# A change to a kernel

A Trainium2 kernel in Tile. Each change is traced through the code before it is run; then its result is given, and at the end why.

## The inputs

From the reference program:

~~~python
D_MODEL = 1024
BATCH = 1
SEQ = 256
DEPTH = 1
CHUNK = 64
A_HEADS = 8
A_LATENT = 128
IDX_HEADS = 8
IDX_DIM = 64
TOPK_KEYS_MAX = 256
A_QBLOCK = 64
REL_BUCKETS = 32
REL_MAX_DIST = 128
SSM_D_INNER = 1024
SSM_HEADDIM = 64
SSM_HEADS = SSM_D_INNER // SSM_HEADDIM
SSM_GROUPS = 4
SSM_STATE = 128
SSM_CONV = 4
SSM_CONV_DIM = SSM_D_INNER + 2 * SSM_GROUPS * SSM_STATE
DT_MIN = 0.001
DT_MAX = 0.1
N_EXPERTS = 32
TOPK_EXPERTS = 4
D_FF_EXPERT = D_MODEL
SWIGLU_LIMIT = 7.0
SWIGLU_ALPHA = 1.702
MOE_BLOCK = 256
DEEPNORM_ALPHA = (2.0 * DEPTH) ** 0.25
DEEPNORM_BETA = (8.0 * DEPTH) ** -0.25
LN_EPS = 1e-5
IN_SPLITS = (A_HEADS * A_LATENT, A_LATENT, IDX_HEADS * IDX_DIM, IDX_DIM, IDX_HEADS,
             SSM_D_INNER, SSM_CONV_DIM, SSM_HEADS, D_MODEL, D_MODEL)
D_IN_PROJ = sum(IN_SPLITS)
kernel_name = "hybrid_dsa_ssd_moe_streaming_block"
~~~

The reference program's inputs, by name, type and shape:

~~~text
x: float32 [1, 256, 1024]
c: float32 [1, 1024]
w_mod: float32 [1, 1024, 6144]
b_mod: float32 [1, 6144]
w_in: float32 [1, 1024, 6872]
kv_norm_w: float32 [1, 128]
idx_k_norm_w: float32 [1, 64]
idx_k_norm_b: float32 [1, 64]
rel_bias: float32 [32, 8]
conv_w: float32 [1, 4, 2048]
conv_b: float32 [1, 2048]
dt_bias: float32 [1, 16]
a_log: float32 [1, 16]
d_skip: float32 [1, 16]
ssm_norm_w: float32 [1, 1024]
w_proj_a: float32 [1, 1024, 1024]
w_proj_b: float32 [1, 1024, 1024]
w_out: float32 [1, 1024, 1024]
ln1_g: float32 [1, 1024]
ln1_b: float32 [1, 1024]
w_router: float32 [1, 1024, 32]
b_router: float32 [1, 32]
w1: float32 [1, 32, 1024, 2048]
b1: float32 [1, 32, 2048]
w2: float32 [1, 32, 1024, 1024]
b2: float32 [1, 32, 1024]
ln2_g: float32 [1, 1024]
ln2_b: float32 [1, 1024]
~~~

## The kernel

This version passes the check below. Parts that the changes do not touch are left out, as marked.

~~~python
import math
from contextlib import ExitStack
import numpy as np
import concourse.bass as bass
import concourse.tile as tile
from concourse import mybir
from concourse._compat import with_exitstack
F32 = mybir.dt.float32
F32R = mybir.dt.float32r
BF = mybir.dt.bfloat16
I32 = mybir.dt.int32
AF = mybir.ActivationFunctionType
OP = mybir.AluOpType
AX = mybir.AxisListType
PSUM = bass.MemoryType.PSUM
P = 128
D = 1024
S = 256
KD = 8
NH = 8
NE = 32
EPS = 1e-5
SWIGLU_LIMIT = 7.0
SWIGLU_ALPHA = 1.702
ALPHA = 2.0 ** 0.25
BIG = 1e30
GONE = -3e38
C_Q, C_KV, C_IQ, C_IK, C_Z, C_XBC, C_DT, C_GA, C_GB = 0, 1024, 1152, 1664, 1736, 2760, 4808, 4824, 5848
UNIT = 2048
RING_A = 4
RING_B = 9
RING_C = 4
EARLY = 4
F1 = F2 = F3 = F5 = 1
F4 = 2
F6 = 0
F7 = 1
F8 = 1
F9 = ()
DQ = 2
UG = (1, 3, 5)
SPL = 0
HW = {1: 2, 2: 2, 3: 2, 4: 6}
WARM = [0, 4, 16, 8, 1]
NA = 512
NB = 768
MARK = 0
MSB = (1, 3, 5, 6, 7)
MSZ = (0, 1, 2)
MSF = (1, 2, 3, 4, 5)
MSG = (0, 1, 2)
W512 = 5
T = 32
M = 64
FULL = 160
LATE = 2
def shape_constants():
    p = np.arange(P)
    f32 = np.float32
    ident = np.eye(P, dtype=f32)
# ... lines 61 to 67 stand in the diff
    adm = np.zeros((P, S), f32)
    adm[:64, 192:] = -BIG
    cst = np.concatenate([ident, trs, iota, fold, tri, tgt, adm, mask3], axis=1).astype(f32)
    rel = np.arange(384) - 255
    half, max_exact = 16, 8
    n = np.abs(rel)
    large = np.full(n.shape, max_exact, np.int64)
    for b in range(1, 9):
        large = np.where(n.astype(np.float64) ** 2 >= 64.0 * 2.0 ** b, max_exact + b, large)
    large = np.minimum(large, half - 1)
    bucket = (rel > 0) * half + np.where(n < max_exact, n, large)
    oh = (np.arange(32)[:, None] == bucket[None, :]).astype(f32)
    return {"cst": np.ascontiguousarray(cst), "t5": np.ascontiguousarray(oh)}
@with_exitstack
def kernel_body(ctx, tc, A, out, dbg=None):
    nc = tc.nc
    mm = nc.tensor.matmul
    tr = nc.tensor.transpose
    act = nc.scalar.activation
    V = nc.vector
    G = nc.gpsimd
    def dump(name, ap):
        if dbg is not None and (dbg is True or name in dbg):
            t = nc.dram_tensor("dbg_" + name, ap.shape, ap.dtype, kind="ExternalOutput").ap()
            nc.sync.dma_start(t, ap)
    def flat(ap):
        return ap.rearrange("p a b -> p (a b)")
    const = ctx.enter_context(tc.tile_pool(name="const", bufs=1))
    ring_a = ctx.enter_context(tc.tile_pool(name="ring_a", bufs=1))
    ring_b = ctx.enter_context(tc.tile_pool(name="ring_b", bufs=1))
    dram = ctx.enter_context(tc.tile_pool(name="dram", bufs=1, space=bass.MemoryType.DRAM))
    mstack = ExitStack()
    mgp = mstack.enter_context(tc.tile_pool(name="mgp", bufs=1, side="right"))
    fstack = ExitStack()
    fp = fstack.enter_context(tc.tile_pool(name="front", bufs=1))
    ps = fstack.enter_context(tc.tile_pool(name="fps", bufs=1, space=PSUM))
    def ring_tile():
        return ring_a.tile([P, UNIT], F32, name="wa", bufs=RING_A)
    last_ins, last_slab = [None], []
    def load_rows(src, tile_fn=ring_tile):
        r, n = src.shape[0] // P, src.shape[1]
        v = tile_fn()[:, :r * n].rearrange("p (a n) -> p a n", n=n)
        last_ins[0] = nc.sync.dma_start(v, src.rearrange("(a p) n -> p a n", p=P)).ins.name
        return v
    def bcast_rows(src, parts):
        n = src.shape[-1]
        return src.rearrange("(o n) -> o n", o=1).to_broadcast([parts, n])
# ... lines 115 to 128 stand in the diff
    b1s = const.tile([96, 2048], BF, name="b1s")
    mod_d = dram.tile([3, 4, 512], F32, name="mod_d")
    epst = const.tile([P, 1], F32, name="epst")
    V.memset(epst, EPS)
    identb = const.tile([P, P], BF, name="identb")
    V.tensor_copy(identb, ident)
    zb = const.tile([P, P], BF, name="zb")
    G.memset(zb, 0.0)
    onesb = const.tile([P, P], BF, name="onesb")
    G.memset(onesb, 1.0)
    def cut(k):
        return slice(k * P, (k + 1) * P)
    def ln_stats(pool, src, n):
        nch = (n + 511) // 512
        st = pool.tile([P, nch, 6], F32, name="ln_st", bufs=2)
        for i in range(nch):
            V.bn_stats(out=st[:, i, :], in_=src[:, i * 512:min(n, (i + 1) * 512)])
        mv = pool.tile([P, 4], F32, name="ln_mv", bufs=4)
        V.bn_aggr(out=mv[:, 0:2], in_=st)
        act(mv[:, 2:3], mv[:, 1:2], AF.Sqrt, bias=epst)
        V.reciprocal(out=mv[:, 3:4], in_=mv[:, 2:3])
        return mv[:, 0:1], mv[:, 3:4]
    def b8f(nm, dt=F32):
        return ring_b.tile([P, UNIT], dt, name=nm, tag="wb", bufs=RING_B)
    def b8(nm, dt=F32):
        return b8f(nm, dt).rearrange("p (k s) -> p k s", k=KD)
    def w512(nm):
        return fp.tile([P, 512], F32, name=nm, tag="w512", bufs=W512)
    def w256(nm):
        return fp.tile([P, S], F32, name=nm, tag="w256", bufs=4)
    def pj():
        return ps.tile([P, 512], F32, name="pj", bufs=3)
    def pm():
        return ps.tile([P, 512], F32, name="pm", bufs=3)
    def ptr():
        return ps.tile([P, 512], F32, name="ptr", bufs=2)
    ones = fp.tile([P, P], F32, name="ones")
    G.memset(ones, 1.0)
    crow = w512("crow")[0:8, 0:P]
    nc.scalar.dma_start(crow, A["c"].rearrange("o (a b) -> (o a) b", b=P))
    prmT = fp.tile([P, 104], F32, name="prmT")
    cT = fp.tile([P, KD], F32, name="cT")
# ... lines 171 to 184 left out
    def mod_step_v(part, k):
# ... lines 186 to 194 left out
        if k == KD - 1:
# ... lines 196 to 199 left out
    def mod_step(part, k, w=None):
# ... lines 201 to 203 left out
        for j in range(4):
            mm(mps[part][32 * j:32 * j + 32, :], lhsT=cT[:, k:k + 1].to_broadcast([P, 32]),
               rhs=w[:, 0, j * 512:(j + 1) * 512], start=(k == 0), stop=(k == KD - 1), skip_group_check=True)
    def mod_done(part):
        mrow = bms.pop()
        V.tensor_tensor(mrow, mps[part], mrow, op=OP.add)
# ... lines 210 to 231 left out
    def mod_half_step(o, q, w, dq=0):
        for a in range(2):
            k = 2 * q + a
            for i in range(2):
                j = 2 * a + i
                mm(o[32 * j:32 * j + 32, :], lhsT=cT[:, k:k + 1].to_broadcast([P, 32]), rhs=w[:, a, i, :],
                   start=(q == (0 if a == 0 else dq)), stop=(q == 3), skip_group_check=True)
    def mod_half_done(h, o, bm):
        V.tensor_tensor(bm, o, bm, op=OP.add)
# ... lines 241 to 250 left out
    def warm(o, n, prev=None):
        for _ in range(n):
            i = mm(o, lhsT=zb, rhs=identb[:, None, :].to_broadcast([P, 4, P]), start=True, stop=True, skip_group_check=True)
# ... lines 254 to 261 left out
    def w_parts():
        return [mgp.tile([P, KD * P], F32R, name=nm, bufs=3) for nm in ("wh", "wl")]
# ... lines 264 to 268 left out
    def half_prod(t, h, parts, ns=(0, 1, 2)):
        wh, wl = parts
        for n, (w, u) in enumerate(((wh, uTh), (wh, uTl), (wl, uTh))):
            if n not in ns:
                continue
            for i in range(4):
                k = 4 * h + i
                for a in range(2):
                    mm(t[:, a * S:(a + 1) * S], lhsT=w[:, i, a * P:(a + 1) * P], rhs=u[:, k, :],
                       start=False, stop=(k == KD - 1 and n == 2), skip_group_check=True)
    xt = [pj(), pj(), pj(), pm()]
    for t in xt:
        mm(t, lhsT=zb, rhs=identb[:, None, :].to_broadcast([P, 4, P]), start=True, stop=False, skip_group_check=True)
    mwa = []
    for q in range(4):
        mwa.append(mod_half_load(0, q))
        if q < 2:
            nc.sync.dma_start(x_t[:, q, :], A["x"][0, q * P:(q + 1) * P, :])
    bmh = [mod_half_bias(0)]
    small = nc.sync.dma_start
# ... lines 289 to 299 left out
    x_load(0, 2)
    mwb = [mod_half_load(1, q) for q in range(2)]
    xn = b8f("xn").rearrange("p (a b) -> p a b", a=2)
    xnT = b8("xnT")
    for tt in range(2):
        mu, rs = ln_stats(fp, x_t[:, tt, :], D)
        V.tensor_scalar(xn[:, tt, :], x_t[:, tt, :], mu, rs, op0=OP.subtract, op1=OP.mult)
    def x_turn(kps):
        for kp in kps:
            t = ptr()
            for a in range(2):
                for tt in range(2):
                    k = 2 * kp + a
                    j = tr(t[:, a * S + tt * P:a * S + (tt + 1) * P], xn[:, tt, k * P:(k + 1) * P], ident)
            v = flat(xnT[:, 2 * kp:2 * kp + 2, :])
            if kp % 2:
                V.tensor_copy(v, t)
            else:
                act(v, t, AF.Copy)
        return j
    x_turn(range(2))
    wh0, wl0 = (v.rearrange("p (k m) -> p k m", k=4) for v in w_parts())
    act(wh0, xw[0, 0], AF.Copy)
    mod_half_done(0, mph, bmh[0])
    wik = b8f("wik")[:, 0:KD * 112].rearrange("p (k n) -> p k n", k=KD)
    G.memset(wik[:, :, 72:96], 0.0)
    dtb = fp.tile([P, 2], F32, name="dtb")
    relb = fp.tile([32, NH], F32, name="relb")
    t5 = b8f("t5")[0:32, 0:384]
    cst2 = fp.tile([P, 512], F32, name="cst2")
    cst3 = b8f("cst3")[:, 0:384]
    kvw = fp.tile([P, P], F32, name="kvw")
    ikw = fp.tile([P, 2, 64], F32, name="ikw")
    dskip = fp.tile([P, 8], F32, name="dskip")
    dsr = A["d_skip"][0].rearrange("(o b t) -> t o b", o=1, t=2)
    def small_a():
        small(wik[:, :, 0:72], w_in[:, C_IK:C_IK + 72].rearrange("(k p) n -> p k n", p=P))
        small(wik[:, :, 96:112], w_in[:, C_DT:C_DT + 16].rearrange("(k p) n -> p k n", p=P))
        small(dtb[96:112, 0:1], A["dt_bias"][0].rearrange("(a o) -> a o", o=1))
        small(dtb[96:112, 1:2], A["a_log"][0].rearrange("(a o) -> a o", o=1))
# ... lines 340 to 348 stand in the diff
        for hf in range(2):
            small(dskip[64 * hf:64 * hf + 64, :], dsr[hf].to_broadcast([64, 8]))
    tri = cst2[:, 0:128]
    tgt = cst2[:, 128:256]
    adm = cst2[:, 256:512]
    mask3 = cst3
    def split_w(src, m=P):
        wh, wl = (v[:, 0:KD * m].rearrange("p (k m) -> p k m", k=KD) for v in w_parts())
        spl_n[0] += 1
        split(src, wh, wl, G if spl_n[0] % 2 == 0 else V)
        return wh, wl
    def prod(o, src, xh, xl, m=P, parts=None):
        wh, wl = parts or split_w(src, m)
        for k in range(KD):
            for i, (a, b) in enumerate(((wh, xh), (wh, xl), (wl, xh))):
                mm(o, lhsT=a[:, k, :], rhs=b[:, k, :], start=(k == 0 and i == 0), stop=(k == KD - 1 and i == 2),
                   skip_group_check=True)
    def slab(c0, n=256):
        return load_rows(w_in[:, c0:c0 + n])
    def pair(w, mid=None):
        t = pj()
        for a in range(2):
            prod(t[:, a * S:(a + 1) * S], w[:, :, a * P:(a + 1) * P], uTh, uTl)
            if mid and a == 0:
                mid()
        return t
    uTh, uTl = b8("uTh", F32R), b8("uTl", F32R)
    parts0 = wh0, wl0
    def modulate_u(h, parts=None, prev=None):
        for k in range(4 * h, 4 * h + 4):
            sc, sh = modT[:, 8 + k:9 + k], modT[:, k:k + 1]
            if k in (2, 5):
                V.tensor_scalar(uTh[:, k, :], xnT[:, k, :], sc, sh, op0=OP.mult, op1=OP.add)
            else:
                i = act(uTh[:, k, :], xnT[:, k, :], AF.Identity, bias=sh, scale=sc)
                if prev:
                    after(i, prev.ins.name)
                    prev = None
            u = w256("u")
            V.tensor_scalar(u, xnT[:, k, :], sc, sh, op0=OP.mult, op1=OP.add)
# ... lines 389 to 423 left out
    small(prm[0:64, :], A["conv_w"][0].rearrange("t (a b) -> (t a) b", b=P))
    small(prm[64:80, :], A["conv_b"][0].rearrange("(a b) -> a b", b=P))
    small(prm[80:88, :], A["ssm_norm_w"][0].rearrange("(a b) -> a b", b=P))
# ... lines 427 to 432 left out
    V.tensor_scalar(flat(x_t), flat(x_t), ALPHA, None, op0=OP.mult)
# ... lines 434 to 436 left out
    xs = b8("xs")
    bc = b8("bc")
    def conv_block(b, t):
        o = (xs if b < 8 else bc)[:, b % 8, :]
# ... lines 441 to 455 left out
    def rel_bias():
        rps = pm()
        relw = fp.tile([32, P], F32, name="relw")
        V.tensor_copy(relw.rearrange("p (h i) -> p h i", h=NH), relb.unsqueeze(2).to_broadcast([32, NH, 16]))
# ... lines 460 to 463 left out
        nc.scalar.dma_start(r_d[:, :, 0:384], rsb.unsqueeze(1).to_broadcast([P, 8, 384]))
# ... lines 465 to 475 left out
    act(flat(xs), flat(xs), AF.Silu)
# ... lines 477 to 497 left out
    V.reciprocal(out=dtmp[:, 2, :], in_=dtmp[:, 2, :])
# ... lines 499 to 511 left out
    for tt in range(2):
# ... lines 513 to 526 left out
    for tt in range(2):
# ... lines 528 to 532 left out
    for i, tt in enumerate((0, 1, 1)):
# ... lines 534 to 543 left out
    dump("xs", xs)
    dump("bc", bc)
    xdt = b8f("xdt").rearrange("p (a b) -> p a b", a=2)
    for tt in range(2):
        for hf in range(2):
            t = ptr()
            for i in range(4):
                tr(t[:, i * P:(i + 1) * P], xs[:, hf * 4 + i, tt * P:(tt + 1) * P], ident)
            V.tensor_tensor(xdt[:, tt, hf * 512:(hf + 1) * 512].rearrange("p (h d) -> p h d", d=64),
                            t.rearrange("p (h d) -> p h d", d=64),
                            dtT[:, tt, hf * 8:(hf + 1) * 8].unsqueeze(2).to_broadcast([P, 8, 64]), op=OP.mult)
# ... lines 555 to 576 left out
    def b1_split():
        f = w512("b1f")
        nc.sync.dma_start(f, A["b1"][0].rearrange("e (q c) -> (e q) c", c=512))
# ... lines 580 to 588 left out
    def kv_chain(tt):
# ... lines 590 to 596 left out
        V.reciprocal(out=st[:, 3:4], in_=st[:, 2:3])
# ... lines 598 to 604 left out
        V.tensor_scalar(wq[:, tt, :], t[:, 64:72], float(np.float32(8.0 ** -0.5)), 0.125, op0=OP.mult, op1=OP.mult)
# ... lines 606 to 608 left out
        V.tensor_tensor(ikx[:, 1:3, :], ikx[:, 0:1, :].to_broadcast([P, 2, 64]), ikw[:, 1:2, :].to_broadcast([P, 2, 64]),
# ... lines 610 to 623 left out
        (V if pr in F9 else G).tensor_tensor(yv, yv, zt, op=OP.mult)
    cbs, lms = {}, {}
    def ssd_a(b):
# ... lines 627 to 634 left out
        for hh in range(2):
# ... lines 636 to 638 left out
            mm(r[:, 0:384], lhsT=sel3[:, h:h + 1].to_broadcast([96, P]), rhs=c3, start=False, stop=True,
               skip_group_check=True)
            lm = fp.tile([P, 384], F32, name="lm", bufs=3)
            for i, bias in enumerate((ncs[:, 0, h:h + 1], suf[:, h:h + 1], ncs[:, 1, h:h + 1])):
# ... lines 643 to 645 left out
    def ssd_b(b):
# ... lines 647 to 654 left out
        V.scalar_tensor_tensor(yT[:, b, :], xs[:, b, :], dskip[:, b:b + 1], yps[:, 0:S], op0=OP.mult, op1=OP.add)
    msteps = [(part, k) for part in (1, 2) for k in range(KD)]
    mdone = []
    def m_step():
        if mdone:
            mod_done(mdone.pop())
        if msteps:
# ... lines 662 to 665 left out
            if k == KD - 1:
# ... lines 667 to 753 left out
        V.reciprocal(out=rst, in_=rst)
        obr[0] = rst
    def ob_out(p):
        t = pm()
        for i in range(2):
            g = 2 * p + i
            mm(t[:, i * S:(i + 1) * S], lhsT=ident[:, 32 * g:32 * g + 1].to_broadcast([P, P]), rhs=obr[0],
# ... lines 761 to 766 left out
    def p_gate(cg, pr, mid=None):
        t = pair(slab(cg + pr * 256), mid)
        sg = w512("sg")
        act(sg, t, AF.Sigmoid)
        sgs[cg, pr] = sg
    mob = b8("mob")
    mgTh = mgp.tile([P, UNIT], F32R, name="mgTh", tag="mgT1").rearrange("p (k s) -> p k s", k=KD)
    mgTl = mgp.tile([P, UNIT], F32R, name="mgTl", tag="mgT2").rearrange("p (k s) -> p k s", k=KD)
    def p_merge(cg, pr):
        wp, xh, xl = ("w_proj_b", obTh, obTl) if cg == C_GB else ("w_proj_a", oaTh, oaTl)
        w = load_rows(A[wp][0][:, pr * 256:(pr + 1) * 256])
# ... lines 778 to 782 left out
        sg = sgs[cg, pr]
        mo = flat(mob[:, 2 * pr:2 * pr + 2, :])
        if cg == C_GB:
            V.tensor_tensor(mo, sg, t, op=OP.mult)
        else:
            V.tensor_tensor(sg, sg, t, op=OP.mult)
            V.tensor_tensor(mo, mo, sg, op=OP.add)
            split(mo, flat(mgTh[:, 2 * pr:2 * pr + 2, :]), flat(mgTl[:, 2 * pr:2 * pr + 2, :]))
    PTs, lgs = {}, {}
    def att_a(tt, hg):
# ... lines 793 to 803 left out
        V.tensor_tensor(lgv, lgv, scos[tt][:, None, :].to_broadcast([P, per, nk]), op=OP.add)
        sm = fp.tile([P, 3, 4], F32, name="sm", bufs=2)
        V.tensor_reduce(out=sm[:, 0, 0:per], in_=lgv, axis=AX.X, op=OP.max, negate=True)
        for i in range(per):
            act(lgv[:, i, :], lgv[:, i, :], AF.Exp, bias=sm[:, 0, i:i + 1], accum_out=sm[:, 1, i:i + 1])
        V.reciprocal(out=sm[:, 2, 0:per], in_=sm[:, 1, 0:per])
        V.tensor_tensor(lgv, lgv, sm[:, 2, 0:per].unsqueeze(2).to_broadcast([P, per, nk]), op=OP.mult)
# ... lines 811 to 814 left out
        if tt not in PTs:
# ... lines 816 to 877 left out
    w1, w2 = A["w1"][0], A["w2"][0]
    wt = {}
    nl = [0]
    def load_b2():
        wt["b2"] = ring2()[0:32, 0:D]
        nc.sync.dma_start(wt["b2"], A["b2"][0])
    def load_fin():
        wt["fin"] = ring2()[0:3, 0:D]
        for r, v in enumerate((mod_rows(2, 2)[0:1, :], A["ln2_g"], A["ln2_b"])):
            nc.sync.dma_start(wt["fin"][r:r + 1, :], v)
    def load_unit(i, blk):
        e, j = divmod(i, 12)
        if j < KD:
# ... lines 891 to 895 left out
        elif e < NE - 1:
            q = j - KD
            wt[i] = load_rows(w2[e, q * 256:(q + 1) * 256, :], ring2)
        else:
            nh, kg = divmod(j - KD, 2)
            wt[i] = load_rows(w2[e, kg * 512:(kg + 1) * 512, nh * 512:(nh + 1) * 512], ring2)
    loads = [lambda blk, i=i: load_unit(i, blk) for i in range(12 * NE)]
    loads.insert(12 * (NE - 1), lambda blk: load_fin())
    loads.insert(12 * (NE - 2), lambda blk: load_b2())
    def load_more(n, blk=None):
        for _ in range(n):
            if loads:
                loads.pop(0)(blk)
# ... lines 909 to 911 left out
    wrt = rwt[:, 0:S].rearrange("p (k e) -> p k e", k=KD)
    wrm = lnp.tile([P, KD, NE], F32, name="wrm")
    nc.scalar.dma_start(wrt, A["w_router"][0].rearrange("(k p) e -> p k e", p=P))
    ws = rwt[:, 256:384].rearrange("p (j e) -> p j e", j=4)
    wsb = lnp.tile([P, 4, NE], F32, name="wsb")
    wv4 = rwt[:, 384:416].rearrange("p (j k) -> p j k", j=4)
    sc2 = const.tile([P, KD], F32, name="sc2")
    sh2 = modT[:, 24:32]
    brb = rwt[:, 416:448]
    nc.scalar.dma_start(brb, bcast_rows(A["b_router"][0], P))
    gbr = w256("gbr")[0:16, 0:P]
    for i, nm in enumerate(("ln1_g", "ln1_b")):
        nc.scalar.dma_start(gbr[8 * i:8 * i + 8, :], A[nm][0].rearrange("(k c) -> k c", c=P))
    gbT = prmT[:, 88:104].rearrange("p (g k) -> p g k", g=2)
    def router_weights():
# ... lines 927 to 929 left out
        V.tensor_scalar(sc2, modT[:, 32:40], 1.0, None, op0=OP.add)
        V.tensor_copy(wv4[:, 0, :], sh2)
        V.tensor_copy(wv4[:, 1, :], sc2)
        V.tensor_tensor(wv4[:, 2, :], sc2, gbT[:, 1, :], op=OP.mult)
        V.tensor_tensor(wv4[:, 3, :], sc2, gbT[:, 0, :], op=OP.mult)
        for j in range(4):
            V.tensor_tensor(wrm, wrt, wv4[:, j, :].unsqueeze(2).to_broadcast([P, KD, NE]), op=OP.mult)
            V.tensor_reduce(out=ws[:, j, :], in_=wrm.rearrange("p k e -> p e k"), axis=AX.X, op=OP.add)
        t = pm()
        mm(t[:, 0:4 * NE], lhsT=ones, rhs=flat(ws), start=True, stop=True)
        V.tensor_copy(flat(wsb), t[:, 0:4 * NE])
# ... lines 941 to 959 left out
    def mod_rows(part, j0):
        return mod_d[part, j0:j0 + 2, :].rearrange("(o a) b -> o (a b)", o=1).to_broadcast([P, D])
# ... lines 962 to 964 left out
    nc.scalar.dma_start(l1g, bcast_rows(A["ln1_g"][0], P))
    lo = b8f("lo")
    l1b = lo[:, 0:D]
    nc.scalar.dma_start(l1b, bcast_rows(A["ln1_b"][0], P))
    load_more(EARLY, last_slab[0])
# ... lines 970 to 972 left out
    ps = rstack.enter_context(tc.tile_pool(name="ops", bufs=1, space=PSUM, reuse_waits="tile"))
    l36 = const.tile([P, 2, 36], F32, name="l36")
    mskb = const.tile([P, 2, NE], BF, name="mskb")
    rm8 = const.tile([P, 2, 8], F32, name="rm8")
    for j in range(4):
        G.memset(l36[:, :, 32 + j:33 + j], -(2.0 ** (100 + j)))
    po = [[ps.tile([P, 512], F32, name="po%d%d" % (tt, hf)) for hf in range(2)] for tt in range(2)]
# ... lines 980 to 982 left out
    def out_mm(tt, hf, k, wh, wl, cs=slice(0, 512)):
        ts = slice(tt * P, (tt + 1) * P)
        for i, (x, w) in enumerate(((mgTh, wh), (mgTl, wh), (mgTh, wl))):
            j = mm(po[tt][hf][:, cs], lhsT=x[:, k, ts], rhs=w[:, cs], start=(k == 0 and i == 0),
                   stop=(k == KD - 1 and i == 2), skip_group_check=True)
        return j
    def out_add(tt, hf, eng, cs=slice(0, 512)):
        o = slice(hf * 512 + cs.start, hf * 512 + cs.stop)
        r1 = x_t[:, tt, o]
        tmp = lo[:, D + o.start:D + o.stop]
        V.tensor_tensor(tmp, po[tt][hf][:, cs], g1b[:, o], op=OP.mult)
# ... lines 994 to 996 left out
    xT2 = b8f("x1T").rearrange("p (t k s) -> p t k s", t=2, k=KD)
    lgt = lnp.tile([P, 2, 2, NE], F32, name="lgt")
# ... lines 999 to 1008 left out
    def sa(*a, **k):
        return seq("A", act(*a, **k))
    def spe(f, *a, **k):
        return seq("T", f(*a, **k))
    def dummies(n):
        for _ in range(n):
            spe(mm, pw, lhsT=zb, rhs=identb[:, None, :].to_broadcast([P, 4, P]), start=True, stop=True, skip_group_check=True)
# ... lines 1016 to 1023 left out
    def route_mm(tt, ks):
        for k in ks:
            spe(mm, prt[tt][:, 0:NE], lhsT=xT2[:, tt, k, :], rhs=wrm[:, k, :], start=(k == 0),
                stop=(k == KD - 1), skip_group_check=True)
    def aggr(mv, st):
        sv(V.bn_aggr, out=mv[:, 0:2], in_=st)
        sa(mv[:, 2:3], mv[:, 1:2], AF.Sqrt, bias=epst)
    def stats_rs(mv, nb=True):
        sv(V.reciprocal, out=mv[:, 3:4], in_=mv[:, 2:3])
# ... lines 1033 to 1045 left out
        sv(V.bn_stats, out=stb[tt][:, i, :], in_=x_t[:, tt, i * 512:(i + 1) * 512])
    def logit_a(tt):
        sv(V.scalar_tensor_tensor, lgt[:, tt, 0, :], wsb[:, 3, :], mv1[tt][:, 4:5], wsb[:, 2, :], op0=OP.mult, op1=OP.add)
    def logit_b(tt):
        sv(V.scalar_tensor_tensor, lgt[:, tt, 0, :], prt[tt][:, 0:NE], mv1[tt][:, 3:4], lgt[:, tt, 0, :],
# ... lines 1051 to 1060 left out
    def top4():
        l, m8 = [l36[:, tt, 0:NE] for tt in range(2)], [rm8[:, tt, :] for tt in range(2)]
        rk = [lnp.tile([P, 36], F32, name="rk", bufs=2) for _ in range(2)]
        for tt in range(2):
            sv(V.scalar_tensor_tensor, l[tt], lgt[:, tt, 1, :], mv2[tt][:, 3:4], wsb[:, 0, :], op0=OP.mult, op1=OP.add)
        for tt in range(2):
            sv(V.max, out=m8[tt], in_=l[tt])
        for tt in range(2):
            sv(V.tensor_copy, m8[tt][:, 4:8], l36[:, tt, 32:36])
        for tt in range(2):
            sv(V.match_replace, out=rk[tt], in_to_replace=m8[tt], in_values=l36[:, tt, :], imm_value=GONE)
        for tt in range(2):
            sv(V.tensor_scalar, mskb[:, tt, :], rk[tt][:, 0:NE], -2e38, None, op0=OP.is_lt)
    for hf in range(2):
        wos = []
        for kk in range(2):
            w = load_rows(A["w_out"][0][kk * 512:(kk + 1) * 512, hf * 512:(hf + 1) * 512])
            for a in range(2):
                q = 2 * kk + a
                if hf and q == 3:
# ... lines 1081 to 1085 left out
                split(w[:, a * 2:a * 2 + 2, :], wh, wl, G if hf and a else V)
                wos.append((wh, wl))
                if hf == 0:
                    for i in range(2):
                        for tt in range(2):
                            out_mm(tt, hf, 2 * q + i, wh[:, i, :], wl[:, i, :])
        if hf == 0:
# ... lines 1093 to 1100 left out
    def last_mm(tt, cs):
        for k in range(KD):
            wh, wl = wos[k // 2]
            j = out_mm(tt, 1, k, wh[:, k % 2, :], wl[:, k % 2, :], cs)
        order["T"] = j.ins.name
# ... lines 1106 to 1153 left out
    top4()
    dump("x1", x_t)
    dump("n2", n2)
    rstack.close()
    mstack.close()
    mp = ctx.enter_context(tc.tile_pool(name="moe", bufs=1, side="right", reuse_waits="tile"))
    ps = ctx.enter_context(tc.tile_pool(name="mps", bufs=1, space=PSUM, reuse_waits="tile"))
    load_more(NR - EARLY)
    acc = [[ps.tile([P, 512], F32, name="acc%d%d" % (tt, hf)) for hf in range(2)] for tt in range(2)]
    X = [ps.tile([P, 512], F32, name="px%d" % i) for i in range(2)]
    Y = [ps.tile([P, 512], F32, name="py%d" % i) for i in range(2)]
    gates = mp.tile([P, 2, NE], F32, name="gates")
    posm = mp.tile([P, 2, NE], F32, name="posm")
    gp = mp.tile([P, 2, NE, 3], BF, name="gp")
    cnt = mp.tile([P, NE + 1], I32, name="cnt")
    trsb = mp.tile([P, P], BF, name="trsb")
    G.tensor_copy(trsb, trs)
    selc = mp.tile([96, NE], BF, name="selc")
    for j in range(3):
        G.tensor_copy(selc[32 * j:32 * j + 32, :], ident[0:32, 0:32])
    t = X[0]
    spe(mm, t[:, 0:32], lhsT=trsb, rhs=mskb[:, 0, :], start=True, stop=True, skip_group_check=True)
    spe(mm, t[:, 32:64], lhsT=trsb, rhs=mskb[:, 1, :], start=True, stop=False, skip_group_check=True)
    spe(mm, t[:, 32:64], lhsT=onesb, rhs=mskb[:, 0, :], start=False, stop=True, skip_group_check=True)
    spe(mm, t[:, 64:96], lhsT=onesb, rhs=mskb[:, 0, :], start=True, stop=False, skip_group_check=True)
    spe(mm, t[:, 64:96], lhsT=onesb, rhs=mskb[:, 1, :], start=False, stop=True, skip_group_check=True)
    for tt in range(2):
        for nh in range(2):
            spe(mm, acc[tt][nh], lhsT=zb, rhs=identb[:, None, :].to_broadcast([P, 4, P]), start=True, stop=False,
                skip_group_check=True)
    pw = Y[1]
    dummies(WARM[4])
    sv(V.scalar_tensor_tensor, flat(posm), t[:, 0:64], 1.0, flat(mskb), op0=OP.add, op1=OP.mult)
    most = mp.tile([P, 1], F32, name="most")
    sv(V.tensor_reduce, out=most, in_=t[:, 64:96], axis=AX.X, op=OP.max)
    sv(V.scalar_tensor_tensor, most, t[:, 64:65], float(FULL - M), most, op0=OP.add, op1=OP.max)
    sv(V.tensor_copy, cnt[:, 0:NE], t[:, 64:96])
    sv(V.tensor_copy, cnt[:, NE:NE + 1], most)
    dump("posm", posm)
    dump("cnt", cnt)
# ... lines 1194 to 1205 stand in the diff
    def onehot(oh, e, io, base):
        for tt in range(2):
            if base:
                V.tensor_scalar(oh[:, tt, :], io, float(base), posm[:, tt, e:e + 1], op0=OP.add, op1=OP.is_equal)
# ... lines 1210 to 1223 stand in the diff
        sT, gs = buf("sT" + nm, [2, P], F32R, bufs), buf("gs" + nm, [1], F32, bufs)
        tb = t.bitcast(BF)
        for tt in range(2):
            tr(tb[:, tt * P:(tt + 1) * P], oh[:, tt, :], identb)
        for tt in range(2):
            mm(t[:, 256:259], lhsT=oh[:, tt, :], rhs=gp[:, tt, e, :], start=(tt == 0), stop=(tt == 1),
               skip_group_check=True)
# ... lines 1231 to 1243 stand in the diff
    def first_bias(e, h, m):
        for c in range(4):
            t, j = h[c * m // P], c * m % P
            mm(t[j:j + m, :], lhsT=selc[:, e:e + 1].to_broadcast([96, m]), rhs=b1v[:, :, c * 256:c * 256 + 256],
               start=True, stop=False, skip_group_check=True)
    def first_mm(w, x, h, m, k):
        for c in range(4):
            t, j = h[c * m // P], c * m % P
            mm(t[j:j + m, :], lhsT=x[:, k, 0:m], rhs=w[:, :, c * 256:c * 256 + 256], start=False,
               stop=(k == KD - 1), skip_group_check=True)
    def turn(us, h, a):
        for i, u in enumerate(us):
            for c in range(2):
                tr(h[i][:, cut(c)], u[:, cut(c)], ident)
            act(a[:, i * 256:i * 256 + 256], h[i][:, 0:256], AF.Copy)
    def second_mm(w, y, a, m, k):
        n = P // m
        j = k % n
        c, q = k % 2, k // 2
        b = q // n * 256 + c * P + q % n * m
        mm(y[m * j:m * j + m, :], lhsT=a[:, b:b + m], rhs=w, start=(k < n), stop=(k >= KD - n), skip_group_check=True)
    def w2_part(e, k, nh):
        if e < NE - 1:
            return wt[e * 12 + KD + k // 2][:, k % 2, nh * 512:(nh + 1) * 512]
        return wt[e * 12 + KD + nh * 2 + k // 4][:, k % 4, :]
    def scale_y(y, gs, tag=None):
        v = [wide(nm, F32R) if tag else buf(nm, [512], F32R, 2) for nm in ("yh", "yl")]
        act(v[0], y, AF.Copy, scale=gs)
        V.scalar_tensor_tensor(v[1], y, gs, v[0].bitcast(F32), op0=OP.mult, op1=OP.subtract)
        return v
    def scatter(nh, sT, v):
        for tt in range(2):
            for y in v:
                mm(acc[tt][nh], lhsT=sT[:, tt, :], rhs=y, start=False, stop=False, skip_group_check=True)
    counts, hints = {}, {}
    def load_count(e):
# ... lines 1280 to 1327 stand in the diff
        with tc.If(counts[e] > LOW[p], label="%s%d_%d" % (nm, e, p)):
            if p < 3:
                will(e, nm, p + 1)
            f(e, p, *a)
# ... lines 1332 to 1344 stand in the diff
            nc.sync.dma_start(v, w2[e, q * 256:(q + 1) * 256, :].rearrange("(a p) n -> p a n", p=P))
            for k in range(2 * q, 2 * q + 2):
                for nh in range(2):
                    second_mm(v[:, k % 2, nh * 512:(nh + 1) * 512], y[nh], a, M, k)
        for nh in range(2):
            scatter(nh, sg[0], scale_y(y[nh], sg[1], "t2k"))
    def gate_values():
        for tt in range(2):
# ... lines 1353 to 1366 stand in the diff
        V.tensor_tensor(gr, gr, gp[:, :, :, 1], op=OP.subtract)
        V.tensor_copy(gp[:, :, :, 2], gr)
    st2 = buf("st2", [2, 2, 6])
    def res(tt, hf, eng):
        cs = slice(hf * 512, (hf + 1) * 512)
        tmp = wide("ftmp")
        V.tensor_tensor(tmp, acc[tt][hf], fin[0][:, cs], op=OP.mult)
        eng.tensor_tensor(x_t[:, tt, cs], x_t[:, tt, cs], tmp, op=OP.add)
    def res_stats(tt, hf):
        V.bn_stats(out=st2[:, tt, hf, :], in_=x_t[:, tt, hf * 512:(hf + 1) * 512])
    fin = {}
    def fin_split():
        r, o = wt["fin"], ring2()
        fin[0], fin[1] = o[:, 0:D], o[:, D:2 * D]
        o = ring2()
        fin[2] = o[:, 0:D]
        h = o[:, D:2 * D].bitcast(BF)[0:96, 0:D]
        V.memset(h, 0.0)
        for j in range(3):
            V.tensor_copy(h[32 * j:32 * j + 3, :], r)
            if j < 2:
                V.tensor_tensor(r, r, h[32 * j:32 * j + 3, :], op=OP.subtract)
        fin[3] = h
    def fin_row(i, hf, t):
        cs = slice(hf * 512, (hf + 1) * 512)
        mm(t, lhsT=selc[:, i:i + 1].to_broadcast([96, P]), rhs=fin[3][:, cs], start=True, stop=True,
           skip_group_check=True)
        if hf:
            V.tensor_copy(fin[i][:, cs], t)
        else:
            act(fin[i][:, cs], t, AF.Copy)
    FC = 768, 864
    fmv = [buf("fmv", [6], bufs=2) for _ in range(2)]
    def fin_mv(tt):
        mv = fmv[tt]
        V.bn_aggr(out=mv[:, 0:2], in_=st2[:, tt])
        act(mv[:, 2:3], mv[:, 1:2], AF.Sqrt, bias=epst)
    def fin_a(tt):
        a = x_t[:, tt, 0:FC[tt]]
        V.scalar_tensor_tensor(a, a, fmv[tt][:, 0:1], fin[1][:, 0:FC[tt]], op0=OP.subtract, op1=OP.mult)
    def fin_nb(tt):
        mv = fmv[tt]
        V.reciprocal(out=mv[:, 3:4], in_=mv[:, 2:3])
        V.scalar_tensor_tensor(mv[:, 4:5], mv[:, 0:1], -1.0, mv[:, 3:4], op0=OP.mult, op1=OP.mult)
    def fin_b(tt):
        mv, fc = fmv[tt], FC[tt]
        a, b = x_t[:, tt, 0:fc], x_t[:, tt, fc:]
        act(b, b, AF.Identity, bias=mv[:, 4:5], scale=mv[:, 3:4])
        G.tensor_tensor(b, b, fin[1][:, fc:], op=OP.mult)
        G.tensor_tensor(b, b, fin[2][:, fc:], op=OP.add)
        V.scalar_tensor_tensor(a, a, mv[:, 3:4], fin[2][:, 0:fc], op0=OP.mult, op1=OP.add)
        o = out[0, tt * P:(tt + 1) * P, :]
        (nc.scalar if tt else nc.sync).dma_start(o[:, 0:fc], a)
        nc.sync.dma_start(o[:, fc:], b)
    order_all = ctx.enter_context(tc.manual_schedule())
    xg, hg = {}, {}
    def pair_hots(q):
        hg[q] = buf("hg", [2, 2, M], bufs=2)
        xg[q] = buf("xg", [KD, 2 * M], bufs=2)
        for i in range(2):
            onehot(hg[q][:, :, i, :], 2 * q + i, iota64[:, 0:M], 0)
    def pair_gather(q, half):
        gather(hg[q].rearrange("p t e s -> p t (e s)"), xg[q], 4 * half, Y[0], 2 * M)
    def xs(e):
        o = e % 2 * M
        return xg[e // 2][:, :, o:o + M]
    pair_hots(0)
    pair_gather(0, 0)
    pair_gather(0, 1)
# ... lines 1436 to 1452 stand in the diff
        for k in range(KD):
# ... lines 1454 to 1488 stand in the diff
            dw = ring2()
            worst = nc.values_load(cnt[0:1, NE:NE + 1], min_val=0, max_val=512)
            with tc.If(worst > FULL):
                for i in range(NE):
                    n = nc.values_load(cnt[0:1, i:i + 1], min_val=0, max_val=256)
                    for base in range(FULL if i else M, 256, M):
                        with tc.If(n > base):
                            rest(i, base, dw)
        if e == NE - 3:
            gTs = wide("gTs")[0:32, :]
            b2s = wt["b2"]
            for tt in range(2):
                t = (X[0], Y[0])[tt]
                tr(t[0:32, 0:P], gates[:, tt, :], ident)
                V.tensor_copy(gTs[:, tt * P:(tt + 1) * P], t[0:32, 0:P])
            for tt in range(2):
                for nh in range(2):
                    mm(acc[tt][nh], lhsT=gTs[:, tt * P:(tt + 1) * P], rhs=b2s[:, nh * 512:(nh + 1) * 512], start=False,
                       stop=False, skip_group_check=True)
            load_more(1)
        if e == NE - 2:
# ... lines 1510 to 1525 stand in the diff
    fin_mv(0)
    fin_a(0)
    fin_nb(0)
    res_stats(1, 1)
    fin_mv(1)
    fin_b(0)
    fin_a(1)
    fin_nb(1)
    fin_b(1)
_INS = ['x', 'c', 'w_mod', 'b_mod', 'w_in', 'kv_norm_w', 'idx_k_norm_w', 'idx_k_norm_b', 'rel_bias', 'conv_w', 'conv_b',
        'dt_bias', 'a_log', 'd_skip', 'ssm_norm_w', 'w_proj_a', 'w_proj_b', 'w_out', 'ln1_g', 'ln1_b', 'w_router',
        'b_router', 'w1', 'b1', 'w2', 'b2', 'ln2_g', 'ln2_b']
def build(nc, inputs, dbg=None):
    arrays = {}
    aps = {}
    items = [(n, np.ascontiguousarray(np.asarray(inputs[n]))) for n in _INS] + list(shape_constants().items())
    for name, a in items:
        arrays["in_" + name] = a
        aps[name] = nc.dram_tensor("in_" + name, a.shape, mybir.dt.from_np(a.dtype), kind="ExternalInput").ap()
    out = nc.dram_tensor("out", (1, S, D), F32, kind="ExternalOutput").ap()
    with tile.TileContext(nc) as tc:
        kernel_body(tc, aps, out, dbg)
    return arrays
def kernel(**inputs):
    import concourse.bacc as bacc
    from concourse.bass_utils import run_bass_kernel_spmd
    nc = bacc.Bacc("TRN2", target_bir_lowering=False, num_devices=1)
    arrays = build(nc, inputs)
    r = run_bass_kernel_spmd(nc, [arrays], core_ids=[0])
    return r.results[0]["out"]
~~~

## The check

Each version is built for the chip and then run in the instruction-level simulator with its race detector on. The run must end, and the outputs must be finite and agree with the reference within bounds. A version can fail by a data race, a semaphore race, a deadlock, NaN or inf, wrong values, a read of memory that it has not written, or a refusal by the build. The simulator fills memory that was never written with NaN and refuses most reads of bytes that still belong to an earlier tile. Tile gives a tile its slot at its first write; tiles of one tag take their slots in the order in which the code first writes them, while other ready work may be reordered; a deadlock over slots is found when the kernel is built.

## Change 1, to the kernel above

~~~diff
--- before.py
+++ after.py
@@ -61,7 +61,7 @@
     tri = (p[:, None] <= p[None, :]).astype(f32)
     tgt = (p[:, None] > p[None, :]).astype(f32)
     trs = (p[:, None] < p[None, :]).astype(f32)
-    iota = np.tile(np.concatenate([p % 32 + 1, p % 64 + 1, p + 1]).astype(f32)[None, :], (P, 1))
+    iota = np.tile(np.concatenate([p % 32 + 1, p % 64 + 1]).astype(f32)[None, :], (P, 1))
     fold = (p[:, None] % 32 == np.arange(32)[None, :]).astype(f32)
     causal = np.where(p[:, None] > p[None, :], f32(-2.0 ** 100), f32(0))
     mask3 = np.concatenate([causal, np.zeros((P, P), f32), causal], axis=1)
@@ -115,14 +115,13 @@
     w_mod = A["w_mod"][0]
     w_in = A["w_in"][0]
     b_mod = A["b_mod"][0]
-    cst = const.tile([P, 672], F32, name="cst")
+    cst = const.tile([P, 544], F32, name="cst")
     nc.scalar.dma_start(cst[:, 0:128], A["cst"][:, 0:128])
     ident = cst[:, 0:128]
     trs = cst[:, 128:256]
     iota32 = cst[:, 256:384]
     iota64 = cst[:, 384:512]
-    iota128 = cst[:, 512:640]
-    fold = cst[:, 640:672]
+    fold = cst[:, 512:544]
     x_t = const.tile([P, 2, D], F32, name="x_t")
     n2 = const.tile([P, 2, D], F32, name="n2")
     modT = const.tile([P, 48], F32, name="modT")
@@ -340,9 +339,9 @@
         small(relb, A["rel_bias"])
         small(t5, A["t5"])
     def small_b():
-        small(cst2, A["cst"][:, 672:1184])
-        small(cst3, A["cst"][:, 1184:1568])
-        small(cst[:, 128:672], A["cst"][:, 128:672])
+        small(cst2, A["cst"][:, 544:1056])
+        small(cst3, A["cst"][:, 1056:1440])
+        small(cst[:, 128:544], A["cst"][:, 128:544])
         small(kvw, bcast_rows(A["kv_norm_w"][0], P))
         small(ikw[:, 0, :], bcast_rows(A["idx_k_norm_w"][0], P))
         small(ikw[:, 1, :], bcast_rows(A["idx_k_norm_b"][0], P))
@@ -1194,12 +1193,10 @@
     def buf(nm, shape, dt=F32, bufs=1, tag=None):
         return mp.tile([P] + shape, dt, name=nm, tag=tag or nm, bufs=bufs)
     def wide(nm, dt=F32):
-        return buf(nm, [512], dt, 4, "t2k")
-    def act_tiles(spare):
-        return (wide("go"), wide("so")) if spare else (buf("gu", [512]), buf("sgm", [256]))
+        return buf(nm, [512], dt, 3, "t2k")
     aT = buf("aT", [256])
     aTs = {1: buf("aT1", [256]), 2: buf("aT2", [512]), 3: buf("aT3", [256])}
-    xo = buf("xo", [KD, M])
+    xo, xp = buf("xo", [KD, M]), buf("xp", [KD, T])
     b1v = b1s.rearrange("p (g c) -> p g c", g=2)
     LOW = {1: T, 2: M, 3: 2 * M}
     WIDE = {1: T, 2: M, 3: T}
@@ -1210,14 +1207,14 @@
             else:
                 V.tensor_scalar(oh[:, tt, :], io, posm[:, tt, e:e + 1], None, op0=OP.is_equal)
     def gather(oh, x, k0, t, m):
-        n = 512 // m
+        n = min(512 // m, KD)
         for i in range(n):
             for tt in range(2):
                 mm(t[:, i * m:(i + 1) * m], lhsT=n2[:, tt, cut(k0 + i)], rhs=oh[:, tt, :], start=(tt == 0),
                    stop=(tt == 1), skip_group_check=True)
         ks = slice(k0, k0 + n)
         o = x[:, ks, :]
-        V.tensor_tensor(o, t.rearrange("p (a s) -> p a s", a=n), sc2[:, ks].unsqueeze(2).to_broadcast([P, n, m]),
+        V.tensor_tensor(o, t[:, 0:n * m].rearrange("p (a s) -> p a s", a=n), sc2[:, ks].unsqueeze(2).to_broadcast([P, n, m]),
                         op=OP.mult)
         G.tensor_tensor(o, o, sh2[:, ks].unsqueeze(2).to_broadcast([P, n, m]), op=OP.add)
     def slots(e, oh, t, nm, bufs):
@@ -1231,13 +1228,11 @@
         V.tensor_copy(flat(sT), tb[:, 0:256])
         V.tensor_reduce(out=gs, in_=t[:, 256:259], axis=AX.X, op=OP.add)
         return sT, gs
-    def swiglu(h, spare=False):
-        (gu, sg), w = act_tiles(spare), 256
-        gt, ut = gu[:, 0:w], gu[:, w:2 * w]
-        V.tensor_scalar(gt, h[:, 0:w], SWIGLU_LIMIT, None, op0=OP.min)
-        sg = sg[:, 0:w]
+    def swiglu(h, nm="u"):
+        gt, sg, ut = buf("gt", [256]), buf("sgm", [256]), buf(nm, [256])
+        V.tensor_scalar(gt, h[:, 0:256], SWIGLU_LIMIT, None, op0=OP.min)
         act(sg, gt, AF.Sigmoid, scale=SWIGLU_ALPHA)
-        V.tensor_scalar(ut, h[:, w:2 * w], -SWIGLU_LIMIT, SWIGLU_LIMIT, op0=OP.max, op1=OP.min)
+        V.tensor_scalar(ut, h[:, 256:512], -SWIGLU_LIMIT, SWIGLU_LIMIT, op0=OP.max, op1=OP.min)
         V.scalar_tensor_tensor(ut, ut, 1.0, gt, op0=OP.add, op1=OP.mult)
         V.tensor_tensor(ut, ut, sg, op=OP.mult)
         return ut
@@ -1280,48 +1275,47 @@
         counts[e] = nc.values_load(cnt[0:1, e:e + 1], min_val=0, max_val=256)
         for p in (1, 2, 3):
             hints[e, p] = counts[e] > LOW[p]
-    more, hots = {}, {}
+    more, hots, us = {}, {}, {}
     def put_hot(e, io, base, nm, bufs=1):
         o = buf("hp" + nm, [2, P], BF, bufs)
         onehot(o, e, io, base)
         return o
-    def own_gather(e, g):
-        gather(g, xo, 0, X[1], M)
-    def more_hots(e, base, io, early=False):
-        g = buf("hgo" if early else "hgx", [2, M])
-        onehot(g, e, iota64[:, 0:M], base)
-        return g, put_hot(e, io, base, "o" if early else "x")
-    def more_in(e, hot, nm):
-        g, put = hot
-        own_gather(e, g)
-        return slots(e, put, Y[1], nm, 1)
+    def gather_hot(nm, e, base, m=M):
+        g = buf(nm, [2, M])[:, :, 0:m]
+        onehot(g, e, iota64[:, 0:m], base)
+        return g
     def more_first(e, p):
         if p == 1:
             with tc.If(counts[e] > M):
-                more[e, 2] = more_in(e, hots[e, 2], "2")
-            x, h, m = xs(e)[:, :, T:M], (Y[0],), T
+                gather(hots[e], xo, 0, X[0], M)
+            x, h = xs(e)[:, :, T:M], (Y[0],)
+        elif p == 2:
+            with tc.If(counts[e] > LOW[3]):
+                gather(gather_hot("hgx", e, LOW[3], T), xp, 0, X[0], T)
+            x, h = xo, (X[1], Y[1])
         else:
-            if p == 3:
-                more[e, 3] = more_in(e, more_hots(e, LOW[3], iota32), "3")
-            m = WIDE[p]
-            x, h = xo, (X[1], Y[1])[0:m // T]
+            x, h = xp, (Y[0],)
+        m = WIDE[p]
         first_bias(e, h, m)
         for k in range(KD):
             first_mm(wt[e * 12 + k], x, h, m, k)
-        us = [swiglu(t, True) for t in h]
-        if p == 1:
-            more[e, 1] = slots(e, hots[e, 1], Y[1], "1", 1)
-        turn(us, h, aTs[p])
+        us[e, p] = [swiglu(t, "u%d%d" % (p, i)) for i, t in enumerate(h)]
     def more_second(e, p, nhs):
         m = WIDE[p]
+        if nhs[0] == 0:
+            t = (X[1],) if p == 1 else (X[1], Y[1]) if p == 2 else (Y[0],)
+            turn(us[e, p], t, aTs[p])
+            more[e, p] = slots(e, put_hot(e, iota64 if p == 2 else iota32, LOW[p], "o"), X[0] if p == 3 else Y[1],
+                               str(p), 1)
         ys = (X[1], Y[1]) if p == 2 else (X[0], Y[0])
-        v = {}
+        v = None
         for nh in nhs:
             for k in range(KD):
                 second_mm(w2_part(e, k, nh), ys[nh], aTs[p], m, k)
-            v[nh] = scale_y(ys[nh], more[e, p][1], "t2k")
-        for nh in nhs:
-            scatter(nh, more[e, p][0], v[nh])
+            if v:
+                scatter(*v)
+            v = nh, more[e, p][0], scale_y(ys[nh], more[e, p][1], "t2k")
+        scatter(*v)
     def will(e, nm, p=1):
         tc.mark_branch_hint_location("%s%d_%d" % (nm, e, p), hint=hints[e, p], engines=[mybir.EngineType.PE])
     def if_more(e, nm, f, *a, p=1):
@@ -1332,13 +1326,14 @@
             if p < 3:
                 if_more(e, nm, f, *a, p=p + 1)
     def rest(e, base, dw):
-        sg = more_in(e, more_hots(e, base, iota64), "2")
+        gather(gather_hot("hgx", e, base), xo, 0, X[1], M)
+        sg = slots(e, put_hot(e, iota64, base, "o"), Y[1], "2", 1)
         h, a = (X[0], Y[0]), aTs[2]
         first_bias(e, h, M)
         for k in range(KD):
             nc.sync.dma_start(dw, w1[e, cut(k), :])
             first_mm(dw.rearrange("p (g c) -> p g c", g=2), xo, h, M, k)
-        turn([swiglu(t, True) for t in h], h, a)
+        turn([swiglu(t, "u2%d" % i) for i, t in enumerate(h)], h, a)
         y = X[1], Y[1]
         for q in range(4):
             v = dw.rearrange("p (a n) -> p a n", n=D)
@@ -1353,14 +1348,14 @@
             m8 = rm8[:, tt, :]
             nm = buf("rnm", [4], bufs=2)
             V.tensor_scalar(nm[:, 0:1], m8[:, 0:1], -1.0, None, op0=OP.mult)
-            ex = buf("rex", [NE], bufs=2)
+            ex = xo[:, 2, tt * NE:(tt + 1) * NE]
             act(ex, l36[:, tt, 0:NE], AF.Exp, bias=nm[:, 0:1])
             V.tensor_tensor(ex, ex, mskb[:, tt, :], op=OP.mult)
             V.tensor_reduce(out=nm[:, 1:2], in_=ex, axis=AX.X, op=OP.add)
             V.reciprocal(out=nm[:, 2:3], in_=nm[:, 1:2])
             V.tensor_scalar(gates[:, tt, :], ex, nm[:, 2:3], None, op0=OP.mult)
         dump("gates", gates)
-        gr = buf("gr", [2, NE])
+        gr = xo[:, 0:2, 0:NE]
         V.tensor_copy(gp[:, :, :, 0], gates)
         V.tensor_tensor(gr, gates, gp[:, :, :, 0], op=OP.subtract)
         V.tensor_copy(gp[:, :, :, 1], gr)
@@ -1436,17 +1431,14 @@
     late = []
     for e in range(NE):
         last = e == NE - 1
-        if e:
-            load_count(e)
         q = e // 2 + 1
         if q < NE // 2 and e % 2 == 0:
             pair_hots(q)
         put = put_hot(e, iota32 if e else iota64, 0, "", 2)
         h, y, m, a = (X[0],), (X[1], Y[1]), T, aT
         if e:
-            hots[e, 1] = put_hot(e, iota32, T, "f")
-            hots[e, 2] = more_hots(e, M, iota64, True)
-            will(e, "a")
+            if_more(e, "a", more_first)
+            will(e, "b0_" if last else "b")
         else:
             h, m, a = (X[0], Y[0]), M, aTs[2]
         first_bias(e, h, m)
@@ -1454,35 +1446,30 @@
             first_mm(wt[e * 12 + k], xs(e), h, m, k)
             if k == 1 and e == 0:
                 gate_values()
-            if e == 0:
-                load_more(1)
-            if k == 1 and last:
-                for v in late:
-                    scatter(*v)
-                for i in range(3):
-                    for hf in range(2):
-                        fin_row(i, hf, (X[1], Y[1])[hf])
-        us = [swiglu(t, i > 0) for i, t in enumerate(h)]
-        if e:
-            if_more(e, "a", more_first)
-            load_more(KD)
+            load_more(1)
+        ub = [swiglu(t, "u2%d" % i if i else "u") for i, t in enumerate(h)]
+        for v in late:
+            scatter(*v)
+        if last:
+            for i in range(3):
+                for hf in range(2):
+                    fin_row(i, hf, (X[1], Y[1])[hf])
+        elif q < NE // 2:
+            pair_gather(q, e % 2)
+        sT, gs = slots(e, put, Y[1], "", 2)
+        turn(ub, h, a)
         if not last:
             if e:
-                will(e, "b")
-            for v in late:
-                scatter(*v)
-            if q < NE // 2:
-                pair_gather(q, e % 2)
-        sT, gs = slots(e, put, Y[1], "", 2)
-        turn(us, h, a)
-        if not last:
+                if_more(e, "b", more_second, (0, 1))
+            load_count(e + 1)
+            hots[e + 1] = gather_hot("hgo", e + 1, M)
+            will(e + 1, "a")
             for k in range(KD):
                 for nh in range(2):
                     second_mm(w2_part(e, k, nh), y[nh], a, m, k)
+                if k % 2 and not (e == LATE and k == KD - 1):
+                    load_more(1)
             late = [(nh, sT, scale_y(y[nh], gs)) for nh in range(2)]
-            if e:
-                if_more(e, "b", more_second, (0, 1))
-            load_more(3 if e == LATE else 4)
         if e == 0:
             V.tensor_scalar(flat(x_t), flat(x_t), ALPHA, None, op0=OP.mult)
         if e == LATE:
@@ -1510,16 +1497,17 @@
             fin_split()
     e = NE - 1
     for nh in range(2):
+        if nh:
+            will(e, "b1_")
+        if_more(e, "b%d_" % nh, more_second, (nh,))
         for k in range(KD):
             second_mm(w2_part(e, k, nh), y[nh], aT, T, k)
-        will(e, "b%d_" % nh)
-        v = scale_y(y[nh], gs)
-        if_more(e, "b%d_" % nh, more_second, (nh,))
-        scatter(nh, sT, v)
+        scatter(nh, sT, scale_y(y[nh], gs))
         if nh == 0:
             for tt in range(2):
                 res(tt, 0, G)
-                res_stats(tt, 0)
+            res_stats(0, 0)
+    res_stats(1, 0)
     res(0, 1, V)
     res_stats(0, 1)
     res(1, 1, G)
~~~

### Trace

1. The diff, hunk by hunk.
- `iota` loses its `p + 1` block; the DRAM `cst` shrinks by 128 columns.
- SBUF `cst` goes 672→544, `iota128` is removed, `fold` moves to 512:544.
- `small_b` offsets shift by 128.
- Tag "t2k" goes from 4 to 3 slots; `act_tiles` is removed; new tile `xp` [KD, T].
- `gather`: `n = min(512 // m, KD)`, PSUM read limited to `n * m` columns.
- `swiglu`: tiles "gt", "sgm" and a named `ut`, 256 columns, one slot each.
- `more_first` and `more_second` are rebuilt: gathers into `xo` and `xp` through X[0]; `turn` and `slots` move to `more_second`; new global `us`.
- `rest` inlines the gather and slots.
- `gate_values`: `ex` and `gr` become views of `xo`.
- Main loop: the "a" blocks come before the main first matmuls, the "b" blocks before the main second matmuls; `load_more` is spread out; `load_count` and `hots` move one trip earlier.
- Tail: `if_more` precedes `second_mm`; `res_stats(1, 0)` moves.

2. Constants. The columns are ident 0:128, trs 128:256, iota 256:512, fold 512:544, tri/tgt/adm 544:1056, mask3 1056:1440. The three `small` loads match. No printed line still names `iota128`.

3. `gather` shapes. m=128 gives n=4, m=64 gives n=8, both 512 columns as before. m=32 gives n=8, 256 columns, into `xp[:, 0:8, :]`. Its one-hot is `buf("hgx", [2, M])[:, :, 0:32]`, and only those written columns are read. Base 128 with `iota64[:, 0:32]` selects positions 129..160, which matches `put_hot(e, iota32, 128, "o")`.

4. Is `xo` safe as scratch? `ex` for tt=0,1 is `xo[:, 2, 0:32]` and `xo[:, 2, 32:64]`; `gr` is `xo[:, 0:2, 0:32]`. They are disjoint, each is written (`act`, subtract) before it is read, and this happens at e=0, k=1, ahead of any conditional gather. A gather with m=M rewrites all 8×64 elements before `first_mm` reads them.

5. Name order. `load_count(e + 1)` and `hots[e + 1]` are set in trip e for e=0..30, so `counts[1]` exists at e=1 and `counts[31]` at e=31. `if_more(e, "b")` runs before `load_count(e + 1)` and uses `counts[e]`. Hints: "a1" is marked in the previous trip, "b1" or "b0_1" after the "a" blocks, "b1_1" in the tail.

6. PSUM in trip e≥1, in trace order, with Tile ordering the accesses to each named tile.
- a1: gather in X[0], read out to `xo`; h=Y[0]; `swiglu` writes "u10".
- a2: gather in X[0] to `xp`; h=(X[1], Y[1]); "u20", "u21". With m=64, `c*m//P` gives h[0], h[0], h[1], h[1] at partitions 0, 64, 0, 64.
- a3: h=Y[0], x=`xp`; "u30".
- The previous trip's y=(X[1], Y[1]) was already read by `scale_y` into "yh"/"yl" before a2 overwrites it.
- Main: `first_bias` starts X[0] with `start=True` per quadrant; no other group opens there until `swiglu` has read it.
- `pair_gather` in Y[0], `slots` in Y[1], `turn` in X[0] into `aT`.
- b1: `turn` in X[1], `slots` in Y[1], ys=(X[0], Y[0]); all free by then, since `aT` holds the main result in SBUF.
- b2: `turn` in (X[1], Y[1]) copies out to `aT2`, `slots` in Y[1] copies out, then ys reuse both banks with `start=(k < n)`.
- b3: `turn` in Y[0], `slots` in X[0], then ys=(X[0], Y[0]).
- Main second matmuls write X[1], Y[1] after the b blocks. No two groups are interleaved in one quadrant of a bank.

7. Does a1 clobber `xg`'s gather bank? At odd e, half 0 of `pair_gather(q)` was read out of Y[0] in trip e−1 inside `gather` itself, so nothing is pending there.

8. Last trip. `fin_row` uses X[1], Y[1] after a2 has read them. Tail nh=0: b blocks, then main y[0]=X[1], scale, scatter, `res(tt, 0)`. Tail nh=1: `nhs[0]` is 1, so `turn` and `slots` are skipped and `aTs[p]`, `more[e, p]` from nh=0 are read under the same condition `counts[e] > LOW[p]`. ys[1] is Y[0] or Y[1], scattered before main y[1]=Y[1] starts. All scatters to `acc[tt][0]` precede `res(tt, 0)`. `res_stats(1, 0)` still precedes `fin_mv(1)`.

9. "t2k" with 3 slots. In `more_second` with nhs=(0,1): `scale_y(0)` writes yh0 (slot 1) and yl0 (slot 2). nh=1 runs its matmuls, then `scatter(*v)` reads yh0, yl0, then `scale_y(1)` writes yh1 (slot 3) and yl1, which needs yh0's slot. That reader is traced earlier and depends on nothing later, so no cycle forms. `rest` scatters each pair right after scaling: the same count. `gTs` at e=29 is written and read outside any block within that trip. `ftmp` has one reader directly after.

10. One-slot tags. "gt": two `swiglu` calls in a row; the first `gt` is last read by the `scalar_tensor_tensor` before the second write, "sgm" by the final multiply. "u": written in trip e, read by `turn(ub, ...)` in trip e; at e=0 the second is "u21", read by the same `turn`. "hgo" for e+1 is written after a1 of e read the previous one. "hpo" is consumed by `slots` in the same block. At e=2, `rest` comes after the b blocks, so "u20", "u21", "sT2", "gs2" are free.

11. Tiles that cross blocks. "u10", "u20", "u21", "u30" are created and written in an "a" block and read in the "b" block under the same condition. No other tile of those tags is written between the two. A skipped pair skips both write and read. The tag order is write a(e), read b(e), write a(e+1), which has no cycle. How the builder releases such a tile is not printed.

12. Weight ring. Per trip before the last, the loads in the two matmul phases are 8 + 4, or 8 + 3 at LATE where `dw` takes the slot: totals unchanged. Each `load_more(1)` at step k follows `first_mm(wt[e*12+k])`, and the "a" blocks that also read those units now lie earlier, so unit e*12+k has no later reader. In the second phase, after k=1,3,5,7 unit KD+k//2 has had both nh reads, and the b blocks lie earlier. One release precedes each load. At e=31 w2 is read only in the tail, and `loads` is drained or nearly so. NR and `ring2` are left out.

13. SBUF, per partition. Removed: `cst` 512, t2k 2048, gu 2048, hpf 512, hpx 512, rex 256, gr 256 = 6144 B. Added: xp 1024, gt 1024, u, u10, u20, u21, u30 5120 = 7168 B. Growth is 1024 B; the total cannot be formed from the printed lines.

14. Weighing. No stale name, unwritten read, bank clash or slot cycle appears. The open risks are the 1 KiB growth and the `us` tiles living across blocks, both build matters. The riskiest new access is yl1 taking yh0's slot with 3 slots, closed by `if v: scatter(*v)` ahead of `scale_y`. The version is expected to pass.

Verdict before the run: it passes the check (chance of passing: 70 in 100).

### Result

The version passed the check. It also gave the right result on a Trainium2 chip.

## Why change 1 passed

A near version deadlocked:

~~~text
DeadlockException: Deadlock detected!
Tile hgo_4897 (needed by I-4881, BassTileConditionalBlock from kernel.py::1478) is waiting for a slot of tag 'hgo' (without tag= or offset=, a tile's tag is its name) of pool 'moe' (bufs=1); all of that tag's slots are held by hgo_4830.
If the tiles on a line above must be live at the same time, raise bufs= for their tag or give some of them another tag.
  line 1541, in kernel: arrays = build(nc, inputs)
  line 1534, in build: with tile.TileContext(nc) as tc:
~~~

From that version to this one:

~~~diff
--- before.py
+++ after.py
@@ -1282,5 +1282,5 @@
         return o
     def gather_hot(nm, e, base, m=M):
-        g = buf(nm, [2, m])
+        g = buf(nm, [2, M])[:, :, 0:m]
         onehot(g, e, iota64[:, 0:m], base)
         return g
@@ -1327,5 +1327,5 @@
                 if_more(e, nm, f, *a, p=p + 1)
     def rest(e, base, dw):
-        gather(gather_hot("hgo", e, base), xo, 0, X[1], M)
+        gather(gather_hot("hgx", e, base), xo, 0, X[1], M)
         sg = slots(e, put_hot(e, iota64, base, "o"), Y[1], "2", 1)
         h, a = (X[0], Y[0]), aTs[2]
~~~

The weak place is the one-slot tag "hgo". `hots[e + 1] = gather_hot("hgo", e + 1, M)` writes the tile in trip e; its reader is `gather(hots[e], xo, 0, X[0], M)` in the a1 block of trip e+1. At e == LATE the block `tc.If(worst > FULL)`, which calls `rest`, is traced between the two: hots[3] is written in trip 2 and read in trip 3.

The near version had `gather_hot("hgo", e, base)` in `rest`. The message says hgo_4897, needed by a conditional block, waits for the only slot of 'hgo', held by hgo_4830. Line 1478 in the message is `with tc.If(worst > FULL):`, and the "hgo" tile live there is hots[3]. That slot is released after a reader traced behind the block, `tc.manual_schedule()` keeps that reader behind the block, and a Tile `If` is scheduled as one unit. The rule is in the message: tiles live at the same time need more bufs or another tag. The build finds the cycle, so no program exists.

The passing line is `gather(gather_hot("hgx", e, base), xo, 0, X[1], M)`. Every "hgx" tile, in `rest` and in the p == 2 branch, is written by `onehot` and read by `gather` in the same statement, so none is live when the next one asks for the slot. "hgo" then alternates: write in trip e, read in a1 of e+1, next write.

The trace in hindsight. The forecast was right, but the closest risk was only half closed. Step 10 came nearest: it follows "hgo" from trip to trip and lists the tags that `rest` reuses, yet never notes that hots[3] is live across the `rest` block nor that `rest` takes "hgx"; step 14 ranked "t2k" riskiest. Step 12 rested on left-out lines (NR, `ring2`), step 11 on unprinted release behaviour. The pass settles the 1024 B growth, the `us` tiles crossing blocks, three "t2k" slots and the ring.

To carry over. When a write to a one-slot tag moves a trip ahead of its reader, list every allocation of that tag traced between the write and the read, rarely taken conditional blocks included; any such allocation whose tile must be live at the same time needs another tag or more bufs.
